# A change to a kernel

A Trainium2 kernel in raw Bass. Each change is traced through the code before it is run; then its result is given, and at the end why.

## The inputs

From the reference program:

~~~python
D_MODEL = 1024
BATCH = 1
SEQ = 256
DEPTH = 2
HEAD_DIM = 64
N_HEADS = 4
MIX_WIDTH = N_HEADS * HEAD_DIM
N_MIXERS = 4
ROPE_THETA = 500000.0
ROPE_FRACTION_DEN = 4
Q_BLOCK = 128
SPARSE_Q_BLOCK = 32
DIFF_DIM = HEAD_DIM // 2
MOBA_BLOCK = 256
MOBA_TOPK = 3
NSA_CMP_LEN = 32
NSA_CMP_STRIDE = 16
NSA_SLC_BLOCK = 64
NSA_TOPN = 16
NSA_WINDOW = 512
NSA_KV_DIM = HEAD_DIM
FFN_HIDDEN = -(-8 * D_MODEL // (3 * 256)) * 256
NEG_INF = -1e30
BIG = 1e30
RMS_EPS = 1e-6
IN_SPLITS = (MIX_WIDTH,) * 10 + (NSA_KV_DIM,) * 6 + (3 * N_HEADS,)
IN_COLS = sum(IN_SPLITS)
kernel_name = "hybrid_gated_sparse_attention_trunk"
_drawn_inputs = setup_inputs
def setup_inputs(seed: int = 0) -> dict:
    key = jax.random.key(seed)
    ks = jax.random.split(key, 21)
    D, L = D_MODEL, DEPTH
    def nrm(k, shape, scale):
        return jax.random.normal(k, shape, jnp.float32) * scale
    def gain(k, shape):
        return 1.0 + nrm(k, shape, 0.05)
    return {
        "x": nrm(ks[0], (BATCH, SEQ, D), 1.0),
        "attn_norm_g": gain(ks[1], (L, D)),
        "w_in": nrm(ks[2], (L, D, IN_COLS), D ** -0.5),
        "diff_qn_g": gain(ks[3], (L, DIFF_DIM)),
        "diff_kn_g": gain(ks[4], (L, DIFF_DIM)),
        "diff_lam": nrm(ks[5], (L, 4, DIFF_DIM), 0.1),
        "diff_subln_g": gain(ks[6], (L, HEAD_DIM)),
        "moba_qn_g": gain(ks[7], (L, HEAD_DIM)),
        "moba_kn_g": gain(ks[8], (L, HEAD_DIM)),
        "nsa_qn_g": gain(ks[9], (L, HEAD_DIM)),
        "nsa_kn_g": gain(ks[10], (L, 3, NSA_KV_DIM)),
        "nsa_cmp_pe": nrm(ks[11], (L, 2, NSA_CMP_LEN, NSA_KV_DIM), 0.1),
        "nsa_cmp_w": nrm(ks[12], (L, 2, NSA_CMP_LEN * NSA_KV_DIM, NSA_KV_DIM), (NSA_CMP_LEN * NSA_KV_DIM) ** -0.5),
        "w_gate": nrm(ks[13], (L, N_MIXERS, D, D), D ** -0.5),
        "b_gate": nrm(ks[14], (L, N_MIXERS, D), 0.01),
        "w_branch": nrm(ks[15], (L, N_MIXERS, MIX_WIDTH, D), MIX_WIDTH ** -0.5),
        "w_out": nrm(ks[16], (L, D, D), D ** -0.5),
        "ffn_norm_g": gain(ks[17], (L, D)),
        "w_ffn_gate": nrm(ks[18], (L, D, FFN_HIDDEN), D ** -0.5),
        "w_ffn_up": nrm(ks[19], (L, D, FFN_HIDDEN), D ** -0.5),
        "w_ffn_down": nrm(ks[20], (L, FFN_HIDDEN, D), FFN_HIDDEN ** -0.5),
    }
def setup_inputs(seed=0):
    import zlib
    import numpy as np
    out = dict(_drawn_inputs(seed))
    spreads = {}
    factors = {'moba_qn_g': 8.0, 'moba_kn_g': 8.0, 'nsa_qn_g': 6.484, 'nsa_kn_g': 7.597, 'b_gate': 8.0}
    for name, (base, spread) in spreads.items():
        noise = np.random.default_rng([zlib.crc32(name.encode()), seed]).standard_normal(out[name].shape)
        drawn = base * np.exp(spread * noise) if base else spread * noise
        out[name] = __import__('jax').numpy.asarray(drawn.astype(out[name].dtype))
    for name, factor in factors.items():
        out[name] = (out[name] * factor).astype(out[name].dtype)
    return out
~~~

## The kernel

This version passes the check below. Parts that the changes do not touch are left out, as marked.

~~~python
import math
from contextlib import ExitStack
import numpy as np
from concourse import mybir
ALU = mybir.AluOpType
ACT = mybir.ActivationFunctionType
AX = mybir.AxisListType
F32 = mybir.dt.float32
F32R = mybir.dt.float32r
BF16 = mybir.dt.bfloat16
U16 = mybir.dt.uint16
P = 128
SEQ, D_MODEL, DEPTH = 256, 1024, 2
NT = SEQ // P
KT = D_MODEL // P
H, HD = 4, 64
MIX = H * HD
# ... lines 18 to 24 stand in the diff
NEG = -1e30
SBQ, SBV, DFQ, DFK, DFV, MBQ, MBK, MBV, NSQ = (MIX * i for i in (0, 2, 3, 4, 5, 6, 7, 8, 9))
NKC = 10 * MIX
NKS, NVS, NKW, NVW, NGT = (NKC + HD * i for i in (2, 3, 4, 5, 6))
G_DQ, G_DK, G_MQ, G_MK, G_NQ, G_KC, G_KS, G_KW, G_SUB = 0, 32, 64, 128, 192, 256, 320, 384, 448
C_ID, C_TRI, C_ONE, C_R32, C_R64, C_CM, C_CZ, C_RC, C_REP, C_MK, C_END = 0, 128, 256, 384, 416, 480, 512, 544, 576, 704, 960
N_IN, N_GATE, N_FFN, N_DOWN = -(-IN_COLS // NC), 8, FFN // FC, FFN // P // 2
CHUNKS = ([("in", g, q) for g in range(N_IN) for q in range(4)]
# ... lines 33 to 40 stand in the diff
U_GATE, U_BR, U_OUT, U_FFN, U_DOWN = (next(n for n, c in enumerate(CHUNKS) if c[0] == k)
                                      for k in ("gate", "branch", "out", "ffn", "down"))
RESULTS = ([("proj", g) for g in range(N_IN)] + [("zg", g) for g in range(N_GATE)]
           + [("merge", (i, c)) for c in range(2) for i in range(4)] + [("xadd", ("out", c)) for c in range(2)]
           + [("act", j) for j in range(N_FFN)] + [("xadd", ("down", c)) for c in range(2)])
def bank_pair(l, step):
    return 2 * ((l * len(RESULTS) + RESULTS.index(step)) % 2)
EARLY = (-4, -3)
# ... lines 49 to 59 stand in the diff
    "Cdeal": 24, "Cjoin": 30, "Csm": (35, 35), "Cp": (35, 38), "Cpt": (38, 38, 39, 39), "Cpv": (41, 41), "Dc": 27,
    "cbuild": 29, "ck": 31, "cks": 31, "cv": 31, "kcprep": 32, "kct": 37, "cr": 35, "cs": 39, "cp": 39,
    "cpt": 43, "cpv": 45, "Ddeal": 31, "Djoin": 35, "Dsm": (41, 41, 46, 46), "Dp": (41, 41, 46, 47),
# ... lines 63 to 72 left out
def maps_of(mixer, n):
    if mixer == "B":
        rows = [slice(64 * (n % 2) + 32 * i, 64 * (n % 2) + 32 * i + 32) for i in range(2)]
        return 1, [(r, n // 2, 2 + n // 2) for r in rows]
    rows = [slice(64 * i, 64 * i + 64) for i in range(2)]
    if mixer == "D":
# ... lines 79 to 86 stand in the diff
}
def steps():
    at = {u: [] for u in range(NCH + 2)}
    def put(u, *step):
        at[u].append(step)
    for kp in range(KT // 2):
        put(PLAN["x"][kp], "pair", ("x", kp))
# ... lines 94 to 100 stand in the diff
        put(PLAN[name], "qk", name)
    for mixer in "CD":
        for kind in ("deal", "join"):
# ... lines 104 to 118 left out
    for kind in ("lambda", "subln", "ngate", "cbuild", "ck", "cv", "cks", "kcprep", "kct", "cr", "cs", "cp", "cpt", "cpv"):
# ... lines 120 to 122 left out
    for i in range(4):
        put(PLAN["sig"][i], "sig", i)
        for c in range(2):
            put(U_BR + 4 * c + i + 1, "merge", (i, c))
    for c in range(2):
# ... lines 128 to 137 stand in the diff
    if kind == "pair":
        return a[0] if a[0] in "oh" or a[1] else a[0] + "0"
    if kind in ("sm", "p", "pt", "pv"):
        return a[0] + kind
    if kind in ("z", "sp", "cum"):
# ... lines 143 to 151 left out
    now = STEPS[u]
    if l == 0:
        late = ("stats", "x")
        now = sorted([s for s in now if s != late] + [late] * (u == STATS_0), key=rank)
# ... lines 156 to 161 left out
ORDER = [s for u in range(NCH + 1) for s in STEPS[u]]
def keys(*kinds):
    return [s for s in ORDER if s[0] in kinds]
class Events:
    def __init__(self, sem, order, absent=0):
        self.sem, self.order, self.count, self.absent = sem, order, absent, absent
        self.place = {k: n for n, k in enumerate(order)}
    def at(self, layer, key):
        return layer * len(self.order) + self.place[key] + 1 - self.absent
    def now(self, key):
        assert self.order[self.count % len(self.order)] == key, (key, self.order[self.count % len(self.order)])
        self.count += 1
        return self.sem
TP, OB, S0, S1, IDLE = range(5)
def second(step):
    kind, a = step
# ... lines 178 to 180 left out
    kind, a = step
    return kind == "pt" and a[0] != "B" and a[1] % 2 == 1 and SLOT[step] % 4 != 0 and SLOT[step] < U_BR
def result_at(u):
    kind, a, b = CHUNKS[u]
# ... lines 185 to 187 left out
def banks_of(step):
    kind, a = step
# ... lines 190 to 195 left out
    if kind in ("qk", "pt", "kct", "cpt", "cr", "cks"):
        return (TP,)
    if kind in ("z", "cum", "sm"):
        return (S0, S1)
    if kind in ("ck", "cs"):
# ... lines 201 to 207 stand in the diff
    kind, a = step
    by_dve = kind in ("pair", "sm", "cs", "cv", "cr", "o")
    return "dve" if by_dve else "act"
BANK_STEPS = [s for s in ORDER if banks_of(s)]
BANK_USES = {b: [s for s in BANK_STEPS if b in banks_of(s) and s[0] != "cum"] for b in range(4)}
def e_of(step):
    kind, a = step
# ... lines 215 to 217 left out
    first = 4 + 2 * n if mixer == "D" and n < 2 else 2 * (n % 2)
# ... lines 219 to 221 left out
    kind, a = step
# ... lines 223 to 229 left out
def trunk_kernel(nc, x, x_t, w_in, w_gate, w_branch, w_out, w_ffn, w_ffn_down,
                 norm_g, gains, lam, cmp_pe, cmp_w, b_gate, const, masks, out):
    with ExitStack() as ctx:
        def sem(name):
            return ctx.enter_context(nc.semaphore(name))
        base = nc.sbuf_base + (-nc.sbuf_base) % 64
        top = [base]
        def place(name, shape, dt, at=None):
            size = int(np.prod(shape[1:])) * (2 if dt in (BF16, U16) else 4)
            offset = top[0] if at is None else at
            if at is None:
                top[0] += size + (-size) % 32
            return nc.alloc_sbuf_tensor_at(name, shape, dt, offset=offset)
# ... lines 243 to 246 left out
        xt = place("xt", [P, KT, 2, SEQ], F32R)
        xt_hi, xt_lo = (xt[:, :, i, :] for i in range(2))
        ot_hi = place("ot_hi", [P, KT, SEQ], F32R)
        ot_lo = place("ot_lo", [P, KT, SEQ], F32R)
        big = top[0]
        proj = place("proj", [P, NT, IN_COLS], F32)
        zg = place("zg", [P, NT, 4, D_MODEL], F32)
        zg_at = big + NT * IN_COLS * 4
        zg_at += (-zg_at) % 32
        end_big = top[0]
# ... lines 257 to 262 left out
        ht_hi = place("ht_hi", [P, FFN // P, SEQ], F32R, at=big)
        ht_lo = place("ht_lo", [P, FFN // P, SEQ], F32R, at=big + 4 * FFN // P * SEQ)
        assert big + 8 * FFN // P * SEQ <= end_big
        sq_dump = place("sq_dump", [P, NT, D_MODEL], F32, at=big)
        osb = place("osb", [P, NT, MIX], F32)
        kcdup = place("kcdup", [P, NT, 2, 2, HD], F32)
        bg = place("bg", [P, 2, D_MODEL], F32)
# ... lines 270 to 283 stand in the diff
        sp_at = top[0]
        eb = place("eb", [P, 4, 384], F32)
        sp_parts = place("sp_parts", [P, 2, 2, 384], F32R, at=sp_at)
# ... lines 287 to 313 left out
        sm = lambda a, n: small[:, a:a + n]
        xss, xr = sm(0, 2), {"x": sm(2, 2), "f": sm(4, 2)}
        half = sm(8, 32)
# ... lines 317 to 327 left out
        acc = [ctx.enter_context(nc.psum_tensor(f"acc{i}", [P, NC], F32)) for i in range(4)]
        att = ctx.enter_context(nc.psum_tensor("att", [P, 4, NC], F32))
        mask32 = eb[:, 0, 0:P]
        causal_add = cst[:, C_MK:C_MK + 2 * P]
        ident, negtri, negone = cst[:, C_ID:C_ID + P], cst[:, C_TRI:C_TRI + P], cst[:, C_ONE:C_ONE + P]
# ... lines 333 to 354 left out
        s_lo = sem("w_lo_ready")
        s_ch = sem("chunk_done")
# ... lines 357 to 359 left out
        att_done = Events(sem("att_done"), att_keys, absent=KT // 2)
        assert all(s[1][0] == "x" for s in att_keys[:KT // 2])
        read_act = Events(sem("att_read_act"), [s for s in BANK_STEPS if reader_of(s) == "act" and s[0] != "z"])
        read_dve = Events(sem("att_read_dve"), [s for s in BANK_STEPS if reader_of(s) == "dve"])
# ... lines 364 to 382 stand in the diff
        s_zc = sem("softplus_chain")
        s_kd = sem("kdup_ready")
        s_dve = sem("vector_chain")
        s_pool = sem("gpsimd_chain")
        s_phalf = sem("exponent_set")
        sub_sq = Events(sem("subln_squares"), keys("subln"))
        pool_done = Events(sem("gpsimd_done"), [s for s in ORDER if s[0] in (
            "stats", "prep", "kcprep", "subln") or (s[0] == "merge" and s[1] in POOL_ADDS)])
        def chunk(l, u):
            return l * NCH + u
        def weight(l, u):
# ... lines 394 to 399 left out
            if kind == "branch":
                return [(w_branch[l, a, :, b * NC:(b + 1) * NC], slice(0, NC))]
            if kind == "out":
                return [(w_out[l, 2 * a * P:(2 * a + 2) * P, b * NC:(b + 1) * NC], slice(0, NC))]
# ... lines 404 to 409 stand in the diff
            return in_cols(CHUNKS[u][1]) if CHUNKS[u][0] == "in" else NC
        def previous(l, uses, step):
            n = uses.index(step)
            return (l, uses[n - 1]) if n else ((l - 1, uses[-1]) if l else None)
        def e_free(engine, l, step):
            mine = e_of(step)[0]
            uses = [s for s in E_STEPS if set(e_of(s)[0]) & set(mine)]
            for e in mine:
                prev = previous(l, [s for s in uses if e in e_of(s)[0]], step)
                if prev:
                    engine.wait_ge(att_done.sem, att_done.at(prev[0], e_of(prev[1])[1]))
# ... lines 421 to 428 left out
        def _(sp):
            def load_chunk(n):
                l, u = divmod(n, NCH)
                if n >= RAW:
                    sp.wait_ge(s_lo, n - RAW + 1)
                for src, cols in weight(l, u):
                    src = src if CHUNKS[u][0] == "ffn" else src.rearrange("(k p) n -> p k n", p=P)
                    sp.dma_start(w_raw[:, n % RAW, :, cols], src).then_inc(s_raw[n % RAW], 16)
            def turn(l, mixer):
                sp.wait_ge(dealt.sem, dealt.at(l, ("deal", mixer)))
                prev = previous(l, keys("join"), ("join", mixer))
                if prev:
                    sp.wait_ge(joined.sem, joined.at(*prev))
# ... lines 442 to 447 stand in the diff
            sp.dma_start(w_raw[:, 0, 1, :], w_in[0, P:2 * P, 0:NC]).then_inc(s_raw[0], 16)
            load_xt(1)
            load_chunk(1)
            load_xt(2)
            load_chunk(2)
            load_xt(3)
# ... lines 454 to 460 stand in the diff
                        c, cols = u - 3, slice((u - 3) * NC, (u - 2) * NC)
                        sp.dma_start(xs[:, :, cols], x[0, :, cols].rearrange("(t p) d -> p t d", p=P)
                                     ).then_inc(s_x[c], 16)
                    if u == 4 and l == 0:
                        sp.dma_start(cst[:, :], const).then_inc(s_const, 16)
                        sp.dma_start(mask32, masks).then_inc(s_mask, 16)
                    if u == 8:
                        if l:
                            sp.wait_ge(pool_done.sem, pool_done.at(l - 1, ("stats", "f")))
                        sp.dma_start(gn[:, :], gains[l].partition_broadcast(P)).then_inc(s_small, 16)
                        sp.dma_start(lamb[:, :, :], lam[l].partition_broadcast(P)).then_inc(s_small, 16)
                        sp.dma_start(pet[:, :, :], cmp_pe[l]).then_inc(s_small, 16)
                    if u == 12:
                        if l:
                            sp.wait_ge(ht_lo_done.sem, ht_lo_done.at(l - 1, ("split", N_FFN - 1)))
                        sp.dma_start(cw[:, :, :, :], cmp_w[l]).then_inc(s_cw, 16)
                    if CHUNKS[u][0] == "gate" and CHUNKS[u][1] % 2 == 0 and CHUNKS[u][2] == 0:
                        i = CHUNKS[u][1] // 2
                        if i >= 2:
                            sp.wait_ge(dve_acc.sem, dve_acc.at(l, ("zg", 2 * i - 3)))
                        elif l:
# ... lines 482 to 488 stand in the diff
            sp.wait_ge(dve_acc.sem, dve_acc.at(DEPTH - 1, ("xadd", ("down", 0))))
            sp.dma_start(y[:, :, 0:NC], xs[:, :, 0:NC]).then_inc(s_out, 16)
            sp.wait_ge(s_tsum, 1)
            sp.dma_start(y[:, 0, NC:], xs[:, 0, NC:]).then_inc(s_out, 16)
            sp.wait_ge(dve_acc.sem, dve_acc.at(DEPTH - 1, ("xadd", ("down", 1))))
            sp.dma_start(y[:, 1, NC:], xs[:, 1, NC:]).then_inc(s_out, 16)
            sp.wait_ge(s_out, 48)
        @block.tensor
        def _(pe):
            def bank_free(l, step):
                for b in banks_of(step):
                    if b == IDLE:
                        n = RESULTS.index(IDLE_OF[step]) - 2
                        before = RESULTS[n]
                        ev = proj_out if before[0] == "proj" else dve_acc
                        pe.wait_ge(ev.sem, ev.at(l, before))
                        if IDLE_USES.index(step):
                            before = IDLE_USES[IDLE_USES.index(step) - 1]
                            ev = read_dve if second(before) else read_act
                            pe.wait_ge(ev.sem, ev.at(l, before))
                        continue
                    prev = previous(l, BANK_USES[b], step)
                    if prev:
                        before = ("cum", prev[1][1]) if prev[1][0] == "z" else prev[1]
                        ev = read_dve if reader_of(before) == "dve" else read_act
                        pe.wait_ge(ev.sem, ev.at(prev[0], before))
            def products(l, u):
                kind, a, b = CHUNKS[u]
                n = chunk(l, u)
                if n == 0:
                    pe.wait_ge(s_hi0, 1)
                else:
# ... lines 521 to 536 stand in the diff
                        "ffn": ("act", a), "down": ("xadd", ("down", b))}[kind]
                bank0 = bank_pair(l, step)
                g = l * len(RESULTS) + RESULTS.index(step) - 2
                if first and g >= 0:
                    ll, before = g // len(RESULTS), RESULTS[g % len(RESULTS)]
                    ev = proj_out if before[0] == "proj" else dve_acc
                    pe.wait_ge(ev.sem, ev.at(ll, before))
                for s in IDLE_USES if first else ():
                    if IDLE_OF[s] == step:
                        ev = read_dve if second(s) else read_act
# ... lines 547 to 569 stand in the diff
                if n < DEPTH * NCH - 1:
                    for k in range(2):
                        if n == 0 and k == 1:
# ... lines 573 to 575 left out
                    if src:
                        pe.wait_ge(read_dve.sem, read_dve.at(l, ("pair", src)))
# ... lines 578 to 580 left out
                    pe.wait_ge(s_lo, n + 1)
                    for t in range(NT):
                        for k in range(2):
                            mm = product(hi, wl, t, k, last=last and k == 1)
                    mm.then_inc(s_ch, 1)
                else:
                    pe.wait_ge(s_lo, n + 1)
                    for t in range(NT):
                        for k in range(2):
                            product(hi, wh, t, k)
                            product(hi, wl, t, k)
                            mm = product(lo, wh, t, k, last=k == 1)
                        mm.then_inc(s_tile if t < NT - 1 else s_ch, 1)
            def pair(l, step):
# ... lines 595 to 597 left out
                    pe.wait_ge(dve_acc.sem, dve_acc.at(l - 1, ("xadd", ("down", kp // 2))))
                if what == "f":
                    pe.wait_ge(dve_acc.sem, dve_acc.at(l, ("xadd", ("out", kp // 2))))
                if what == "m":
                    ev = merged_done if kp // 2 else pool_done
                    pe.wait_ge(ev.sem, ev.at(l, ("merge", (3, kp // 2))))
# ... lines 604 to 616 left out
                    pe.wait_ge(proj_out.sem, proj_out.at(l, ("proj", 0)))
# ... lines 618 to 620 left out
                    pe.wait_ge(act_misc.sem, act_misc.at(l, ("ngate", None)))
                else:
                    pe.wait_ge(pool_done.sem, pool_done.at(l, ("prep", name[0])))
# ... lines 624 to 673 left out
                pe.wait_ge(dve_misc.sem, dve_misc.at(l, ("sp", step[1])))
# ... lines 675 to 694 left out
            def times_v(l, step):
# ... lines 696 to 699 left out
                    pe.wait_ge(proj_out.sem, proj_out.at(l, ("proj", 1)))
                if m == 0 and mixer != "D":
                    bank_free(l, out_step(mixer))
                if mixer == "B":
                    pb, v0 = pt_slots(src)[0], DFV + m * HD
                    for t in range(NT):
                        dst = att[:, OB, t * MIX + m * HD:t * MIX + (m + 1) * HD]
                        for s in range(t + 1):
                            mm = pe.matmul(dst, ptb[:, pb, (t + s) * P:(t + s + 1) * P], proj[:, s, v0:v0 + HD],
                                           start=s == 0, stop=s == t, skip_group_check=True)
                else:
                    n, v0 = {"A": (m, SBV + 2 * m * HD), "C": (m, MBV + 2 * m * HD),
                             "D": (m // 2, (NVS, NVW)[m % 2])}[mixer]
                    for s in range(NT):
                        for i in range(2):
                            v = v0 if mixer == "D" else v0 + i * HD
                            mm = pe.matmul(att[i * HD:(i + 1) * HD, OB, n * SEQ + s * P:(n + 1) * SEQ], proj[:, s, v:v + HD],
# ... lines 717 to 719 left out
            def compress(l, step):
                bank_free(l, step)
                pe.wait_ge(dve_misc.sem, dve_misc.at(l, ("cbuild", None)))
                pe.wait_ge(s_cw, 16 * (l + 1))
                m, b = (0, S0) if step[0] == "ck" else (1, S1)
                for j in range(0, CMP_STRIDE, 4):
                    for i in range(4):
                        mm = pe.matmul(att[32 * i:32 * i + 32, b, 0:HD], cblk[:, m, j + i, :], cw[:, m, j + i, :],
                                       start=j == 0, stop=j == CMP_STRIDE - 4)
                mm.then_inc(att_done.now(step), 1)
# ... lines 730 to 734 left out
            for l in range(DEPTH):
                for u in range(NCH):
                    for ll, step in steps_at(l, u):
                        kind, a = step
# ... lines 739 to 750 stand in the diff
                            scores(l, step)
                        elif kind == "cum":
                            cumulate(l, step)
# ... lines 754 to 759 left out
                        elif kind == "cr":
                            bank_free(l, step)
                            pe.wait_ge(read_dve.sem, read_dve.at(l, ("cv", None)))
                            pe.matmul(att[:, TP, 0:HD], cst[:, C_REP:C_REP + P], vcs[:, :], start=True, stop=True
                                      ).then_inc(att_done.now(step), 1)
# ... lines 765 to 771 left out
                            pe.wait_ge(pool_done.sem, pool_done.at(l, ("kcprep", None)))
# ... lines 773 to 776 left out
                            pe.wait_ge(read_act.sem, read_act.at(l, ("kct", None)))
# ... lines 778 to 794 left out
        def _(act):
# ... lines 796 to 833 left out
            def qk_copy(l, step):
# ... lines 835 to 838 left out
                        act.wait_ge(dve_misc.sem, dve_misc.at(l - 1, ("cbuild", None)))
# ... lines 840 to 843 left out
                act.activation(qkt[name[0] in "BD"][:, m:m + 2, :].rearrange("p m t -> p (m t)"), att[:, TP, :], copy,
                               scale=HD ** -0.5 if name == "Aq" else 1.0).then_inc(read_act.now(step), 1)
# ... lines 846 to 852 left out
            def exps(l, step):
# ... lines 854 to 862 left out
                ins.then_inc(act_misc.now(step), 1)
            softplus_chain = [0]
            def do(l, step):
                kind, a = step
                if kind == "proj":
                    act.wait_ge(s_ch, chunk(l, 4 * a + 4))
                    if a == 0:
                        act.wait_ge(pool_done.sem, pool_done.at(l, ("stats", "x")))
                    N = in_cols(a)
                    for t in range(NT):
                        ins = act.activation(proj[:, t, a * NC:a * NC + N], acc[bank_pair(l, step) + t][:, 0:N],
# ... lines 874 to 898 stand in the diff
                    if a == "x" and l == 0:
                        for landed in s_x:
                            act.wait_ge(landed, 16)
                    else:
                        prev = (l - 1, ("xadd", ("down", 1))) if a == "x" else (l, ("xadd", ("out", 1)))
                        act.wait_ge(dve_acc.sem, dve_acc.at(*prev))
                    for t in range(NT):
                        ins = act.activation(sq_dump[:, t, :], xs[:, t, :], ACT.Square, accum_out=xss[:, t:t + 1])
                    ins.then_inc(act_misc.now(step), 1)
                elif kind == "lambda":
                    act.wait_ge(lam_sums.sem, lam_sums.at(l, step))
                    act.activation(lexp, lsum, ACT.Exp).then_inc(act_misc.now(step), 1)
# ... lines 911 to 935 left out
                        act.wait_ge(att_done.sem, att_done.at(l - 1, ("cpv", None)))
# ... lines 937 to 939 left out
                    act.wait_ge(proj_out.sem, proj_out.at(l, ("proj", {"B": 2, "C": 3, "D": 5}[a])))
                    if a != "B":
                        act.wait_ge(dve_misc.sem, dve_misc.at(l, ("prep", {"C": "B", "D": "C"}[a])))
# ... lines 943 to 986 left out
                    act.wait_ge(dve_acc.sem, dve_acc.at(l, ("zg", 2 * a + 1)))
# ... lines 988 to 1015 left out
        def _(dve):
# ... lines 1017 to 1048 left out
            def do(l, step):
# ... lines 1050 to 1060 left out
                elif kind == "merge":
                    i, c = a
                    dve.wait_ge(s_ch, chunk(l, U_BR + 4 * c + i + 1))
                    dve.wait_ge(act_misc.sem, act_misc.at(l, ("sig", i)))
# ... lines 1065 to 1067 left out
                        dve.wait_ge(pool_done.sem, pool_done.at(l, ("merge", before)))
                    if a == (1, 1):
                        dve.wait_ge(pool_done.sem, pool_done.at(l, ("merge", (3, 0))))
# ... lines 1071 to 1074 left out
                    if a == (3, 1):
                        dve.wait_ge(dve_acc.sem, dve_acc.at(l, step))
                        dve.wait_ge(pool_done.sem, pool_done.at(l, ("merge", (2, c))))
# ... lines 1078 to 1080 left out
                elif kind == "xadd":
                    what, c = a
# ... lines 1083 to 1088 left out
                    dve.wait_ge(s_ch, chunk(l, CHUNKS.index(("out", 3, c) if what == "out" else ("down", N_DOWN - 1, c)) + 1))
                    cols = slice(c * NC, (c + 1) * NC)
                    for t in range(first_tile, NT):
# ... lines 1092 to 1117 stand in the diff
                    dve.wait_ge(s_small, 48 * (l + 1))
                    lv = lamb[:, :, :].rearrange("p (a b) d -> p a b d", b=2)
                    lp = rot_l[:, :].rearrange("p (a d) -> p a d", a=2)
                    settled(dve.tensor_tensor(lp, lv[:, :, 0, :], lv[:, :, 1, :], ALU.mult))
                    dve.tensor_reduce(lsum, lp, AX.X, ALU.add).then_inc(lam_sums.now(step), 1)
                    dve.wait_ge(act_misc.sem, act_misc.at(l, step))
                    settled(dve.tensor_tensor(nlam, lexp[:, 1:2], lexp[:, 0:1], ALU.subtract))
                    dve.tensor_scalar(nlam, nlam, -lam_init(l), None, ALU.add).then_inc(dve_misc.now(step), 1)
                elif kind == "prep":
                    dve.wait_ge(act_misc.sem, act_misc.at(l, step))
# ... lines 1128 to 1166 left out
                    dve.wait_ge(act_misc.sem, act_misc.at(l, ("sm", a)))
# ... lines 1168 to 1233 left out
                    dve.wait_ge(act_misc.sem, act_misc.at(l, ("cs", None)))
# ... lines 1235 to 1262 left out
        def _(pool):
# ... lines 1264 to 1298 left out
            for l in range(DEPTH):
                for u in range(NCH):
                    for step in STEPS[u]:
# ... lines 1302 to 1305 left out
                        elif kind == "prep":
# ... lines 1307 to 1322 left out
                            ins.then_inc(pool_done.now(step), 1)
                            pool.wait_ge(pool_done.sem, pool_done.at(l, step))
                        elif kind == "deal":
# ... lines 1326 to 1330 left out
                            for t in range(NT):
                                for src, c0, c1 in srcs:
                                    ins = pool.tensor_copy(halves_in[:, t, :, c0:c1],
# ... lines 1334 to 1340 stand in the diff
                                dst = qkt[a == "D"][:, :, t * P:(t + 1) * P].bitcast(U16)
                                ins = pool.tensor_copy(dst.rearrange("p m (q s) -> p m q s", s=2),
                                                       halves_t[:, t, :, :, :].rearrange("p s m q -> p m q s"))
                            ins.then_inc(joined.now(step), 1)
                        elif kind == "kcprep":
# ... lines 1346 to 1353 left out
                            rotate(v, tables, r, bufs).then_inc(pool_done.now(step), 1)
                            pool.wait_ge(pool_done.sem, pool_done.at(l, step))
                        elif kind == "subln":
                            pool.wait_ge(read_dve.sem, read_dve.at(l, ("o", "B")))
# ... lines 1358 to 1360 left out
                            pool.tensor_tensor(osq[:, :, :], ob, ob, ALU.mult).then_inc(sub_sq.now(step), 1)
# ... lines 1362 to 1365 left out
                            settled(pool.tensor_tensor(obv, obv, obr.rearrange("p (t h) -> p t h", t=NT).unsqueeze(3)
                                                       .to_broadcast([P, NT, H, HD]), ALU.mult))
                            for t in range(NT):
                                ins = pool.tensor_tensor(obv[:, t, :, :], obv[:, t, :, :], gn[:, G_SUB:G_SUB + HD].unsqueeze(1)
# ... lines 1370 to 1382 stand in the diff
                                pool.wait_ge(pool_done.sem, pool_done.at(l, ("merge", (a[0] - 1, a[1]))))
                            cols, half_ = (slice(c * NC, (c + 1) * NC) for c in (a[1], a[0] % 2))
                            pool.tensor_tensor(merged[:, :, cols], merged[:, :, cols], prod[:, :, half_], ALU.add
                                               ).then_inc(pool_done.now(step), 1)
# ... lines 1387 to 1415 left out
def kernel(x, attn_norm_g, w_in, diff_qn_g, diff_kn_g, diff_lam, diff_subln_g, moba_qn_g, moba_kn_g,
# ... lines 1417 to 1420 left out
    L = DEPTH
    arr = lambda a: np.ascontiguousarray(a)
    columns = lambda g: np.asarray(g).reshape(L, KT, P).transpose(0, 2, 1)
# ... lines 1424 to 1431 stand in the diff
        "lam": np.asarray(diff_lam),
        "cmp_pe": np.asarray(nsa_cmp_pe).reshape(L, 2, 2, CMP_STRIDE, HD).transpose(0, 2, 4, 1, 3)
                    .reshape(L, P, 2, CMP_STRIDE),
# ... lines 1435 to 1448 left out
~~~

## The check

Each version is built for the chip and then run in the instruction-level simulator with its race detector on. The run must end, and the outputs must be finite and agree with the reference within bounds. A version can fail by a data race, a semaphore race, a deadlock, NaN or inf, wrong values, a read of memory that it has not written, or a refusal by the build. The simulator fills memory that was never written with NaN and refuses most reads of bytes that still belong to an earlier tile.

## Change 1, to the kernel above

~~~diff
--- before.py
+++ after.py
@@ -18,7 +18,7 @@
 DD = HD // 2
 IN_COLS = 10 * MIX + 6 * HD + 3 * H
 FFN = 2816
-FC = 128
+FC = 256
 NC = 512
 CMP_LEN, CMP_STRIDE, NCMP = 32, 16, 15
 EPS = 1e-6
@@ -33,8 +33,8 @@
           + [("gate", g, q) for g in range(N_GATE) for q in range(4)]
           + [("branch", i, c) for c in range(2) for i in range(4)]
           + [("out", q, c) for q, c in ((0, 0), (1, 0), (0, 1), (2, 0), (3, 0), (1, 1), (2, 1), (3, 1))]
-          + [("ffn", j, q) for j, q in ((0, 0), (1, 0), (0, 1), (1, 1))]
-          + [("ffn", j, q) for j in range(2, N_FFN) for q in range(2)]
+          + [("ffn", j, q) for half in range(2) for j in range(2) for q in (2 * half, 2 * half + 1)]
+          + [("ffn", j, q) for j in range(2, N_FFN) for q in range(4)]
           + [("down", j, c) for c in range(2) for j in range(N_DOWN)])
 NCH = len(CHUNKS)
 POOL_ADDS = (1, 0), (2, 0), (3, 0), (1, 1), (2, 1)
@@ -49,11 +49,11 @@
 WARM_UP = 12
 RAW, WR, LEAD = 4, 4, 2
 STATS_0 = 3
-TURN_AT = {33: "C", 40: "D"}
+TURN_AT = {33: "C", 40: "D"} | {CHUNKS.index(("ffn", j, 3)) + 9: j for j in range(N_FFN)}
 def in_cols(g):
     return min(NC, IN_COLS - g * NC)
 PLAN = {
-    "rows": 4, "stats": 1, "lambda": 14, "x": (0, 0, 1, 2), "f": (-2, -1, 1, 1), "m": (-1, -1, 2, 3),
+    "stats": 1, "stats_f": 3, "lambda": 14, "x": (0, 0, 1, 2), "f": (-2, -1, 2, 3), "m": (-1, -1, 2, 3),
     "sig": (49, 53, 57, 57), "o": (22, 44, 44, 58), "subln": 38, "prep": (13, 18, 25), "ngate": 25, "Aq": 6,
     "Ak": 7, "Az": (9, 14), "Asp": (9, 14), "Acum": (13, 17), "Apv": (21, 21), "Bq": 19, "Bk": 20,
     "Bsm": (21, 21, 27, 27), "Bp": (21, 24, 27, 29), "Bpt": (24, 27, 29, 32), "Bpv": (27, 29, 33, 35), "Bo": 36,
@@ -79,8 +79,8 @@
         return 1, [(r, n // 2, 2 + n % 2) for r in rows]
     return 0, [(r, n, 2 + n) for r in rows]
 RANK = {
-    "x0": 0, "f0": 0, "m0": 0, "proj": 4, "zg": 4, "merge": 2, "xadd": 0.5, "act": 4, "silu": 4, "hid": 4.5,
-    "split": 5, "rows": 1, "Acum": 5.5, "Dp": 6, "cpv": 3.5, "sig": 4.5, "Cpv": 3, "cbuild": 1.5, "kct": 2,
+    "x0": 0, "f0": 0, "m0": 0, "proj": 4, "zg": 4, "merge": 2, "xadd": 0.5, "act": 4,
+    "split": 5, "Acum": 5.5, "Dp": 6, "cpv": 3.5, "sig": 4.5, "Cpv": 3, "cbuild": 1.5, "kct": 2,
     "x": 0.5, "Asp": 6, "Bpv": 4.5, "ck": 1, "cv": 1.5, "cs": 3.5, "prep": 0.5, "Csm": 3, "Dpv": 4.5,
     "lambda": 2.5, "stats": 1.5, "subln": 6, "Bsm": 4, "Bpt": 6, "ngate": 1.5, "Cp": 3.5, "kcprep": 2, "f": 4,
     "Bp": 5.5,
@@ -94,7 +94,7 @@
         put(U_FFN + PLAN["f"][kp], "pair", ("f", kp))
         put(U_OUT + PLAN["m"][kp], "pair", ("m", kp))
     put(PLAN["stats"], "stats", "x")
-    put(U_FFN + PLAN["stats"], "stats", "f")
+    put(U_FFN + PLAN["stats_f"], "stats", "f")
     for g in range(N_IN):
         put(4 * g + 4, "proj", g)
     for name in ("Aq", "Ak", "Bq", "Bk", "Dc"):
@@ -128,10 +128,9 @@
         put(CHUNKS.index(("out", 3, c)) + 1, "xadd", ("out", c))
         put(U_DOWN + N_DOWN * (c + 1), "xadd", ("down", c))
     for j in range(N_FFN):
-        done = CHUNKS.index(("ffn", j, 1)) + 1
-        for n, kind in ((0, "act"), (2, "silu"), (2, "hid"), (3, "split")):
+        done = CHUNKS.index(("ffn", j, 3)) + 1
+        for n, kind in ((0, "act"), (0, "hdeal"), (3, "hjoin"), (6, "split")):
             put(done + n, kind, j)
-    put(U_FFN + PLAN["rows"], "rows", None)
     return {u: sorted(s, key=rank) for u, s in at.items()}
 def name_of(step):
     kind, a = step
@@ -201,7 +200,7 @@
         return (S0,)
     if kind == "cv":
         return (S1,)
-    if kind in ("o", "rows"):
+    if kind == "o":
         return (OB,)
     return ()
 def reader_of(step):
@@ -270,14 +269,14 @@
         big2 = top[0]
         cw = place("cw", [P, 2, CMP_STRIDE, HD], F32)
         eb_more = place("eb_more", [P, 4, 384], F32, at=big2)
-        gate_up = place("gate_up", [P, 2, 2, SEQ], F32, at=big2)
-        silu = place("silu", [P, 2, SEQ], F32, at=big2 + 16 * SEQ)
-        hid = place("hid", [P, 2, SEQ], F32, at=big2 + 24 * SEQ)
-        assert big2 + 32 * SEQ <= top[0]
-        rows_at = big + 8 * FFN // P * SEQ
-        rows = place("rows", [P, SEQ], F32, at=rows_at)
-        spread = place("spread", [P, NT, P], F32, at=rows_at + 4 * SEQ)
-        assert rows_at + 8 * SEQ <= end_big
+        silu = place("silu", [P, 2, NT, FC], F32, at=big2)
+        hid = place("hid", [P, 2, NT, FC], F32, at=big2 + 16 * FC)
+        assert big2 + 32 * FC <= top[0]
+        tail = big + 8 * FFN // P * SEQ
+        hid_halves = place("hid_halves", [P, 2, NT, 2, FC], U16, at=tail)
+        hid_halves_t = place("hid_halves_t", [P, 2, NT, 2, 2, P], U16, at=tail + 16 * FC)
+        hid_t = place("hid_t", [P, 2, SEQ], F32, at=tail + 32 * FC)
+        assert tail + 40 * FC <= end_big
         qkt = [place(f"qkt{i}", [P, 4, SEQ], F32) for i in range(2)]
         kct = place("kct", [P, 2, 16], F32)
         kcvt = place("kcvt", [P, 2, SEQ], F32)
@@ -364,19 +363,19 @@
         hi_done = Events(sem("hi_done"), keys("pair"))
         ht_hi_done = Events(sem("ht_hi_done"), keys("split"))
         ht_lo_done = Events(sem("ht_lo_done"), keys("split"))
-        halves = Events(sem("gate_up_first_parts"), keys("act"))
-        scaled = Events(sem("gate_up_scaled"), keys("act"))
-        hid_done = Events(sem("hid_done"), keys("hid"))
-        spread_done = Events(sem("rstd_spread"), keys("rows"))
+        silu_done = Events(sem("silu_done"), keys("act"))
+        hid_dealt = Events(sem("hid_dealt"), keys("hdeal"))
+        hid_joined = Events(sem("hid_joined"), keys("hjoin"))
         proj_out = Events(sem("proj_read"), keys("proj"))
         act_misc = Events(sem("scalar_small"), [s for s in ORDER if s[0] in (
-            "stats", "lambda", "prep", "ngate", "kcprep", "cs", "sig", "silu", "sm")])
+            "stats", "lambda", "prep", "ngate", "kcprep", "cs", "sig", "sm")])
         dve_acc = Events(sem("acc_read_dve"), keys("zg", "merge", "xadd", "act"))
         dve_misc = Events(sem("vector_small"), [s for s in ORDER if s[0] in (
             "lambda", "prep", "ngate", "kcprep", "subln", "cbuild", "p", "sp", "cp")])
         dealt = Events(sem("halves_dealt"), keys("deal"))
         joined = Events(sem("qkt_joined"), keys("join"))
         s_turn = sem("halves_transposed")
+        s_hturn = [sem(f"hid_halves_transposed{i}") for i in range(2)]
         merged_done = Events(sem("merged_done"), [("merge", (3, 1))])
         cs_max = Events(sem("cs_max_done"), keys("cs"))
         lam_sums = Events(sem("lambda_sums"), keys("lambda"))
@@ -404,6 +403,10 @@
             if kind == "ffn":
                 return [(w_ffn[l, a, b], slice(0, NC))]
             return [(w_ffn_down[l, 2 * a * P:(2 * a + 2) * P, b * NC:(b + 1) * NC], slice(0, NC))]
+        def turned(l, what):
+            if what in ("C", "D"):
+                return 16 * NT * (2 * l + "CD".index(what) + 1)
+            return 16 * NT * (l * len(range(what % 2, N_FFN, 2)) + what // 2 + 1)
         def raw_value(n):
             return 16 * (n // RAW + 1)
         def width(u):
@@ -442,6 +445,14 @@
                 for t in range(NT):
                     sp.dma_start_transpose(halves_t[:, t, :, :, :].rearrange("p s m q -> p (s m) q"),
                                            halves_in[:, t, :, :].rearrange("p s c -> p (s c)")).then_inc(s_turn, 16)
+            def turn_hid(l, j):
+                sp.wait_ge(hid_dealt.sem, hid_dealt.at(l, ("hdeal", j)))
+                if j > 1:
+                    sp.wait_ge(hid_joined.sem, hid_joined.at(l, ("hjoin", j - 2)))
+                for t in range(NT):
+                    sp.dma_start_transpose(hid_halves_t[:, j % 2, t, :, :, :].rearrange("p s k q -> p (s k) q"),
+                                           hid_halves[:, j % 2, t, :, :].rearrange("p s c -> p (s c)")
+                                           ).then_inc(s_hturn[j % 2], 16)
             def load_xt(kp):
                 sp.dma_start(xt_raw[:, 2 * kp:2 * kp + 2, :], x_t[:, 2 * kp:2 * kp + 2, :]).then_inc(s_xt[kp], 16)
             load_xt(0)
@@ -454,7 +465,7 @@
             for l in range(DEPTH):
                 for u in range(NCH):
                     if u in TURN_AT:
-                        turn(l, TURN_AT[u])
+                        (turn if TURN_AT[u] in ("C", "D") else turn_hid)(l, TURN_AT[u])
                     if chunk(l, u) > 2:
                         load_chunk(chunk(l, u))
                     if u in (3, 4) and l == 0:
@@ -482,7 +493,7 @@
                             sp.wait_ge(dve_acc.sem, dve_acc.at(l - 1, ("zg", 2 * i + 5)))
                         sp.dma_start(bg[:, i % 2, :], b_gate[l, i].partition_broadcast(P)
                                      ).then_inc(s_bg[i % 2], 16)
-                    if u == U_FFN + 6 and l + 1 < DEPTH:
+                    if u == U_FFN + 12 and l + 1 < DEPTH:
                         sp.wait_ge(read_dve.sem, read_dve.at(l, ("pair", ("f", KT // 2 - 1))))
                         sp.dma_start(gt[:, :], norm_g[l + 1]).then_inc(s_gt, 16)
             y = out[0].rearrange("(t p) d -> p t d", p=P)
@@ -521,16 +532,16 @@
                     pe.wait_ge(s_hi, n + 1)
                 N = width(u)
                 first, last = {"in": (b == 0, b == 3), "gate": (b == 0, b == 3), "branch": (True, True),
-                               "out": (a == 0, a == 3), "ffn": (b == 0, b == 1),
+                               "out": (a == 0, a == 3), "ffn": (b == 0, b == 3),
                                "down": (a == 0, a == N_DOWN - 1)}[kind]
                 hi, lo, k0 = {"branch": (ot_hi, ot_lo, 2 * a), "out": (xt_hi, xt_lo, 2 * a),
                               "down": (ht_hi, ht_lo, 2 * a)}.get(kind, (xt_hi, xt_lo, 2 * b))
-                src = {"in": ("x", b) if a == 0 else None, "ffn": None, "gate": None,
+                src = {"in": ("x", b) if a == 0 else None, "ffn": ("f", b) if a == 0 else None, "gate": None,
                        "branch": ("o", a) if b == 0 else None, "out": ("m", a) if b == 0 else None,
                        "down": None}[kind]
                 if kind == "down" and b == 0:
-                    pe.wait_ge(ht_hi_done.sem, ht_hi_done.at(l, ("split", 2 * a + 1)))
-                    pe.wait_ge(ht_lo_done.sem, ht_lo_done.at(l, ("split", 2 * a + 1)))
+                    pe.wait_ge(ht_hi_done.sem, ht_hi_done.at(l, ("split", a)))
+                    pe.wait_ge(ht_lo_done.sem, ht_lo_done.at(l, ("split", a)))
                 if src:
                     pe.wait_ge(hi_done.sem, hi_done.at(l, ("pair", src)))
                 step = {"in": ("proj", a), "gate": ("zg", a), "branch": ("merge", (a, b)), "out": ("xadd", ("out", b)),
@@ -547,23 +558,6 @@
                         pe.wait_ge(ev.sem, ev.at(l, s))
                 wh = w_hi[:, n % WR, :, :]
                 wl = w_lo[:, n % WR, :, :]
-                if kind == "ffn":
-                    wh4, wl4 = (w.rearrange("p a (b c) -> p (a b) c", b=2) for w in (wh, wl))
-                    for k in range(4):
-                        if a == 0 and k % 2 == 0:
-                            ready = ("pair", ("f", 2 * b + k // 2))
-                            pe.wait_ge(hi_done.sem, hi_done.at(l, ready))
-                            pe.wait_ge(read_dve.sem, read_dve.at(l, ready))
-                        for i in range(2):
-                            pe.matmul(acc[bank0 + i][:, :], wh4[:, k, i * FC:(i + 1) * FC],
-                                      xt[:, 4 * b + k, :, :].rearrange("p i t -> p (i t)"), start=first and k == 0, stop=False)
-                    pe.wait_ge(s_lo, n + 1)
-                    for k in range(4):
-                        for i in range(2):
-                            mm = pe.matmul(acc[bank0 + i][:, 0:SEQ], wl4[:, k, i * FC:(i + 1) * FC], xt_hi[:, 4 * b + k, :],
-                                           start=False, stop=last and k == 3)
-                    mm.then_inc(s_ch, 1)
-                    return
                 def product(x_part, w_part, t, k, first=False, last=False):
                     return pe.matmul(acc[bank0 + t][:, 0:N], x_part[:, k0 + k, t * P:(t + 1) * P], w_part[:, k, 0:N],
                                      start=first, stop=last)
@@ -739,12 +733,6 @@
                         if kind == "pair":
                             if own_transpose(step) and (ll or a[0] != "x"):
                                 pair(ll, step)
-                        elif kind == "rows":
-                            bank_free(ll, step)
-                            pe.wait_ge(spread_done.sem, spread_done.at(ll, step))
-                            for t in range(NT):
-                                mm = pe.matmul(att[:, OB, t * P:(t + 1) * P], spread[:, t, :], ident, start=True, stop=True)
-                            mm.then_inc(att_done.now(step), 1)
                         elif kind == "qk":
                             qk(l, step)
                         elif kind in ("z", "sm"):
@@ -874,25 +862,20 @@
                                              copy, scale=xr["x"][:, t:t + 1])
                     ins.then_inc(proj_out.now(step), 1)
                 elif kind == "act":
-                    act.wait_ge(s_ch, chunk(l, CHUNKS.index(("ffn", a, 1)) + 1))
+                    act.wait_ge(s_ch, chunk(l, CHUNKS.index(("ffn", a, 3)) + 1))
+                    if a == 0:
+                        act.wait_ge(pool_done.sem, pool_done.at(l, ("stats", "f")))
                     if a > 1:
-                        act.wait_ge(hid_done.sem, hid_done.at(l, ("hid", a - 2)))
+                        act.wait_ge(dve_acc.sem, dve_acc.at(l, ("act", a - 2)))
                     elif l:
                         act.wait_ge(s_cw, 16 * (l + 1))
-                    for i in range(2):
-                        ins = act.activation(gate_up[:, a % 2, i, :], acc[bank_pair(l, step) + i][:, 0:SEQ], copy)
-                    ins.then_inc(halves.now(step), 1)
-                elif kind == "silu":
-                    act.wait_ge(scaled.sem, scaled.at(l, ("act", a)))
-                    if a > 1:
-                        act.wait_ge(hid_done.sem, hid_done.at(l, ("hid", a - 2)))
-                    act.activation(silu[:, a % 2, :], gate_up[:, a % 2, 0, :], ACT.Silu).then_inc(act_misc.now(step), 1)
+                    for t in range(NT):
+                        ins = act.activation(silu[:, a % 2, t, :], acc[bank_pair(l, step) + t][:, 0:FC], ACT.Silu,
+                                             scale=xr["f"][:, t:t + 1])
+                    ins.then_inc(silu_done.now(step), 1)
                 elif kind == "split":
-                    act.wait_ge(hid_done.sem, hid_done.at(l, ("hid", a)))
-                    act.activation(ht_hi[:, a, :], hid[:, a % 2, :], copy).then_inc(ht_hi_done.now(step), 1)
-                elif kind == "rows":
-                    act.wait_ge(att_done.sem, att_done.at(l, step))
-                    act.activation(rows[:, :], att[:, OB, 0:SEQ], copy).then_inc(read_act.now(step), 1)
+                    act.wait_ge(hid_joined.sem, hid_joined.at(l, ("hjoin", a)))
+                    act.activation(ht_hi[:, 2 * a:2 * a + 2, :], hid_t[:, :, :], copy).then_inc(ht_hi_done.now(step), 1)
                 elif kind == "pair":
                     pair_hi(l, step)
                 elif kind == "stats":
@@ -1092,26 +1075,19 @@
                         ins = dve.tensor_tensor(xs[:, t, cols], acc[bank_pair(l, step) + t][:, :], xs[:, t, cols], ALU.add)
                     ins.then_inc(dve_acc.now(step), 1)
                 elif kind == "act":
-                    dve.wait_ge(halves.sem, halves.at(l, step))
-                    for i in range(2):
-                        ins = dve.tensor_tensor(gate_up[:, a % 2, i, :], acc[bank_pair(l, step) + i][:, SEQ:],
-                                                gate_up[:, a % 2, i, :], ALU.add)
+                    dve.wait_ge(silu_done.sem, silu_done.at(l, step))
+                    if a > 1:
+                        dve.wait_ge(hid_dealt.sem, hid_dealt.at(l, ("hdeal", a - 2)))
+                    for t in range(NT):
+                        ins = dve.scalar_tensor_tensor(out=hid[:, a % 2, t, :], in0=acc[bank_pair(l, step) + t][:, FC:],
+                                                       scalar=xr["f"][:, t:t + 1], in1=silu[:, a % 2, t, :],
+                                                       op0=ALU.mult, op1=ALU.mult)
                     ins.then_inc(dve_acc.now(step), 1)
-                elif kind == "hid":
-                    dve.wait_ge(act_misc.sem, act_misc.at(l, ("silu", a)))
-                    if a > 1:
-                        dve.wait_ge(ht_hi_done.sem, ht_hi_done.at(l, ("split", a - 2)))
-                        dve.wait_ge(ht_lo_done.sem, ht_lo_done.at(l, ("split", a - 2)))
-                    dve.tensor_tensor(hid[:, a % 2, :], silu[:, a % 2, :], gate_up[:, a % 2, 1, :], ALU.mult
-                                      ).then_inc(hid_done.now(step), 1)
                 elif kind == "split":
                     dve.wait_ge(ht_hi_done.sem, ht_hi_done.at(l, step))
-                    dve.tensor_tensor(ht_lo[:, a, :], hid[:, a % 2, :], ht_hi[:, a, :].bitcast(F32), ALU.subtract
+                    dve.tensor_tensor(ht_lo[:, 2 * a:2 * a + 2, :], hid_t[:, :, :],
+                                      ht_hi[:, 2 * a:2 * a + 2, :].bitcast(F32), ALU.subtract
                                       ).then_inc(ht_lo_done.now(step), 1)
-                elif kind == "rows":
-                    dve.wait_ge(pool_done.sem, pool_done.at(l, ("stats", "f")))
-                    dve.tensor_copy(spread[:, :, :], xr["f"].unsqueeze(2).to_broadcast([P, NT, P])
-                                    ).then_inc(spread_done.now(step), 1)
                 elif kind == "pair":
                     pair_lo(l, step)
                 elif kind == "lambda":
@@ -1334,7 +1310,7 @@
                                                            src[:, t, :].bitcast(U16).rearrange("p (c s) -> p s c", s=2))
                             ins.then_inc(dealt.now(step), 1)
                         elif kind == "join":
-                            pool.wait_ge(s_turn, 32 * (2 * l + "CD".index(a) + 1))
+                            pool.wait_ge(s_turn, turned(l, a))
                             last = {"C": ("z", PAIRS["A"] - 1), "D": ("sm", ("B", PAIRS["B"] - 1))}[a]
                             pool.wait_ge(att_done.sem, att_done.at(l, last))
                             for t in range(NT):
@@ -1370,13 +1346,21 @@
                                                          .to_broadcast([P, H, HD]), ALU.mult)
                             ins.then_inc(pool_done.now(step), 1)
                             pool.wait_ge(pool_done.sem, pool_done.at(l, step))
-                        elif kind == "act":
-                            pool.wait_ge(dve_acc.sem, dve_acc.at(l, step))
-                            if a == 0:
-                                pool.wait_ge(read_act.sem, read_act.at(l, ("rows", None)))
-                            for i in range(2):
-                                ins = pool.tensor_tensor(gate_up[:, a % 2, i, :], gate_up[:, a % 2, i, :], rows[:, :], ALU.mult)
-                            ins.then_inc(scaled.now(step), 1)
+                        elif kind == "hdeal":
+                            pool.wait_ge(dve_acc.sem, dve_acc.at(l, ("act", a)))
+                            for t in range(NT):
+                                ins = pool.tensor_copy(hid_halves[:, a % 2, t, :, :],
+                                                       hid[:, a % 2, t, :].bitcast(U16).rearrange("p (c s) -> p s c", s=2))
+                            ins.then_inc(hid_dealt.now(step), 1)
+                        elif kind == "hjoin":
+                            pool.wait_ge(s_hturn[a % 2], turned(l, a))
+                            if a:
+                                pool.wait_ge(ht_lo_done.sem, ht_lo_done.at(l, ("split", a - 1)))
+                            for t in range(NT):
+                                dst = hid_t[:, :, t * P:(t + 1) * P].bitcast(U16)
+                                ins = pool.tensor_copy(dst.rearrange("p k (q s) -> p k q s", s=2),
+                                                       hid_halves_t[:, a % 2, t, :, :, :].rearrange("p s k q -> p k q s"))
+                            ins.then_inc(hid_joined.now(step), 1)
                         elif kind == "merge" and a in POOL_ADDS:
                             pool.wait_ge(dve_acc.sem, dve_acc.at(l, step))
                             if a[0] > 1:
@@ -1424,8 +1408,8 @@
     const, masks = constants()
     arrays = {
         "x": x, "x_t": np.asarray(x)[0].T.reshape(KT, P, SEQ).transpose(1, 0, 2), "w_in": w_in, "w_gate": w_gate, "w_branch": w_branch, "w_out": w_out,
-        "w_ffn": np.stack([np.asarray(w).reshape(L, 2, 4, P, N_FFN, FC) for w in (w_ffn_gate, w_ffn_up)], axis=6)
-                   .transpose(0, 4, 1, 3, 2, 6, 5).reshape(L, N_FFN, 2, P, 2, NC), "w_ffn_down": w_ffn_down,
+        "w_ffn": np.stack([np.asarray(w).reshape(L, 4, 2, P, N_FFN, FC) for w in (w_ffn_gate, w_ffn_up)], axis=6)
+                   .transpose(0, 4, 1, 3, 2, 6, 5).reshape(L, N_FFN, 4, P, 2, NC), "w_ffn_down": w_ffn_down,
         "norm_g": np.concatenate([columns(attn_norm_g), columns(ffn_norm_g)], axis=2),
         "gains": np.concatenate([np.asarray(a).reshape(L, -1) for a in (
             diff_qn_g, diff_kn_g, moba_qn_g, moba_kn_g, nsa_qn_g, nsa_kn_g, diff_subln_g)], axis=1),
~~~

### Trace

1. The diff, in order.
 - FC 128→256, so N_FFN = 2816/256 = 11.
 - The `ffn` chunks take four q each, still 44; j 0 and 1 are interleaved.
 - TURN_AT gains 11 turns; PLAN moves `f` to (-2,-1,2,3) and `stats` for f to U_FFN+3; `rows` goes.
 - RANK loses names; `silu`, `hid` and `rows` give way to `hdeal`, `hjoin`, with `split` at done+6; OB loses `rows`.
 - SBUF: `silu`, `hid` at big2; `hid_halves`, `hid_halves_t`, `hid_t` at tail.
 - Semaphores: silu_done, hid_dealt, hid_joined, s_hturn[2] replace four.
 - `turned`, `turn_hid`; the gt load moves to U_FFN+12.
 - PE: ffn goes through the common products, and `down` a waits for split a.
 - ACT, DVE and Pool bodies for act, hdeal, hjoin and split change, as does the host layout of w_ffn.

2. Weights. The host reshapes to (L, 4, 2, P, 11, 256), stacks on axis 6 and transposes to (L, j, q, P, k, 2, 256). Row = 256q+128k+p; `w_ffn[l, a, b]` is [P, 2, 512] with gate in columns 0:256 and up in 256:512. PE uses `k0` = 2b, so k runs 0..7. Down chunk a takes `k0 = 2 * a` and rows 256a onward, and split a writes ht blocks 2a and 2a+1. The indices agree.

3. Chunk order and xt. Offsets from U_FFN: (0,0)0 (0,1)1 (1,0)2 (1,1)3 (0,2)4 (0,3)5 (1,2)6 (1,3)7, then 4j+q. Pairs f 0..3 stand at -2, -1, 2, 3, and out (3,1) is at -1. Is xt read before its pair? `"ffn": ("f", b) if a == 0` waits hi_done, and `read_dve.at(l, ("pair", src))` covers the low half. The j=1 chunks follow the j=0 chunks of the same q on PE, so those waits cover them too.

4. Accumulator banks. RESULTS shrinks from 48 to 37 entries, so pairs flip in layer 1. Does a wait assume even length? `g = l * len(RESULTS) + RESULTS.index(step) - 2` is global: layer 1's proj 0 has g = 35, xadd down 0, which had the same parity. Act 0 (index 24) follows xadd out 0 (22), and act 1 follows xadd out 1. Down 0 (35) waits for act 9, down 1 for act 10. The address of an IDLE transposition is in lines left out; the visible waits are per layer. Two open groups, act 0 and act 1, lie in different banks, so `first_mm` of one does not clear the other's bits (the Trainium skill's PSUM page: one bank × quadrant is cleared).

5. PSUM readers. ACT reads `[:, 0:FC]`, DVE reads `[:, FC:]` of the same bank. DVE waits `silu_done.at(l, step)`, so they never overlap, and PE reuses the bank after dve_acc. `scalar_tensor_tensor` has one PSUM tensor, one SBUF tensor and a [P,1] fp32 scalar, and the PSUM page allows one PSUM tensor input on VectorE. Is `xr["f"]` written first? ACT waits `("stats", "f")` at a = 0; stats is at +3, act 0 at +6; DVE inherits it through silu_done. The value is silu(r·gate)·(r·up), right for a norm factored out of the product.

6. Space. silu is 2·2·256·4 = 4096 bytes, hid the same: 8192 = 32·FC, exactly the size of cw. tail = big+45056; halves 4096, turned halves 4096, hid_t 2048, ending at 55296. proj 23648 + zg 32768 gives 56416 for end_big, so the assertion holds with 1120 bytes left.

7. Aliases. tail covers zg's t=1 rows from byte 5024 to 15264. Can Pool overwrite zg before a merge reads it? `hdeal` waits dve_acc act a, behind every merge on DVE, an in-order queue. Sig writes precede those merges. In layer 1 zg is written after xadd down, behind `ht_lo_done.at(l, ("split", a))` up to 10, hence behind every hjoin and every transpose. cw for layer 1 waits split N_FFN-1 = 10, after hid and silu were read. Act 0 writing over cw is behind PE's compress through s_ch.

8. The new ring, slot a%2. silu a waits dve_acc act a-2. hid a waits `hid_dealt` a-2. hid_halves a is written after Pool, in program order, ran hjoin a-2, which waited for that transpose: hjoin 0 at +9, hdeal 2 at +12; hjoin 1 at +11, hdeal 3 at +16. hid_halves_t waits hid_joined j-2. hid_t waits ht_lo_done a-1, and that follows ACT's read through ht_hi_done.

9. Semaphore values. Parity 0 has 6 turns a layer, parity 1 has 5; each adds 32. `turned(0,10)` = 32·6 = 192; `turned(1,0)` = 32·7 = 224; `turned(1,1)` = 32·6 = 192. Could turn j+2 fill turn j's count? It is issued only after joined j, which needed the full count. Neighbouring turns use different semaphores. All transposes issue from SP, one stream. C still gets 32(2l+1).

10. Transposition. Input [128 tokens, (s c)] = 512 columns with c = 128k+q; the output's block (s k) holds [q, token]. hjoin reads `p s k q -> p k q s` and stores pairs into fp32 words at [q, k, token]. hid_t has feature 256a+128k+q, which is what split copies. Offsets are multiples of 32 bytes. The uint16 copies are integer-exact.

11. Deadlock. done: 6, 8, 12, 16, ..., 44. hjoin at done+3, split done+6, SP turn at done+8. Reaching turn T requires load T-1, hence s_lo of chunk T-5 = done+3. With LEAD 2 that split appears to belong to step done+1, ahead of both hjoin and split on any engine. Critical trip: Pool's hjoin 1 (+11) waits for split 0 (+12), which needs hjoin 0 (+9) and, before it on ACT, act 2 with chunk 11. Chunk 11 needs act 0 out of the bank and weights from about +9. ACT's chunk 14 needs load 14, after turn 0, which needs hid_dealt 0 (+6). No cycle. Last trip: turn 10 at +52 = U_DOWN+8, below NCH; split 10 at U_DOWN+6; down (10,0) at U_DOWN+10.

12. Remaining places. gt at +12 waits pair f 3 at +3. Without `rows`, OB's next user waits on the preceding OB reader through BANK_USES. Ranks for hdeal and hjoin rely on a default in an unprinted line; `deal` and `join` have no printed rank either.

13. Weighing: no fault survives. The riskiest access is the DMA write to hid_halves_t beside Pool's read, closed by `sp.wait_ge(hid_joined.sem, hid_joined.at(l, ("hjoin", j - 2)))`. The flip of bank pairs under unprinted lines remains the doubt. The forecast is a pass.

Verdict before the run: it passes the check (chance of passing: 85 in 100).

### Result

The version passed the check. It also gave the right result on a Trainium2 chip.

## Why change 1 passed

A near version failed with a semaphore race:

~~~text
SemaphoreRace: Pool (I-8714) waits for semaphore $143 halves_transposed >= 96, which can be met by SP (I-306) (incremented it to 80), SP (I-307) (incremented it to 96) and also by SP (I-307) (incremented it to 96), SP (I-313) (incremented it to 112): on hardware the wait may pass after either.
~~~

From that version to this one:

~~~diff
--- before.py
+++ after.py
@@ -376,4 +376,5 @@
         joined = Events(sem("qkt_joined"), keys("join"))
         s_turn = sem("halves_transposed")
+        s_hturn = [sem(f"hid_halves_transposed{i}") for i in range(2)]
         merged_done = Events(sem("merged_done"), [("merge", (3, 1))])
         cs_max = Events(sem("cs_max_done"), keys("cs"))
@@ -404,5 +405,7 @@
             return [(w_ffn_down[l, 2 * a * P:(2 * a + 2) * P, b * NC:(b + 1) * NC], slice(0, NC))]
         def turned(l, what):
-            return 16 * NT * (l * len(TURN_AT) + list(TURN_AT.values()).index(what) + 1)
+            if what in ("C", "D"):
+                return 16 * NT * (2 * l + "CD".index(what) + 1)
+            return 16 * NT * (l * len(range(what % 2, N_FFN, 2)) + what // 2 + 1)
         def raw_value(n):
             return 16 * (n // RAW + 1)
@@ -449,5 +452,6 @@
                 for t in range(NT):
                     sp.dma_start_transpose(hid_halves_t[:, j % 2, t, :, :, :].rearrange("p s k q -> p (s k) q"),
-                                           hid_halves[:, j % 2, t, :, :].rearrange("p s c -> p (s c)")).then_inc(s_turn, 16)
+                                           hid_halves[:, j % 2, t, :, :].rearrange("p s c -> p (s c)")
+                                           ).then_inc(s_hturn[j % 2], 16)
             def load_xt(kp):
                 sp.dma_start(xt_raw[:, 2 * kp:2 * kp + 2, :], x_t[:, 2 * kp:2 * kp + 2, :]).then_inc(s_xt[kp], 16)
@@ -1350,5 +1354,5 @@
                             ins.then_inc(hid_dealt.now(step), 1)
                         elif kind == "hjoin":
-                            pool.wait_ge(s_turn, turned(l, a))
+                            pool.wait_ge(s_hturn[a % 2], turned(l, a))
                             if a:
                                 pool.wait_ge(ht_lo_done.sem, ht_lo_done.at(l, ("split", a - 1)))
~~~

The place where it could most easily have broken is the completion count of the new transposes. In `turn_hid`, turn 1 waits only for `hid_dealt` 1, and Pool runs hdeal 1 (+8) before hjoin 0 (+9), so turns 0 and 1 can be in flight together.

In the near version every turn added to `halves_transposed`. C, D and turn 0 end at 32, 64 and 96, and Pool's hjoin 0 waited for 96. SP (I-306) and (I-307), to 80 and 96, are by this count the two transposes of turn 0; (I-313), to 112, is likely the first of turn 1. The message says the wait can be met by either pairing.

The rule comes from the message and from the Trainium skill's DMA page: engines finish independently, so when two DMAs in flight share a semaphore, the later one's early increments can fill the earlier one's count. Then hjoin would read bytes of `hid_halves_t` that have not landed; that failure on a chip was not run.

This version keeps the two apart by `.then_inc(s_hturn[j % 2], 16)` and `pool.wait_ge(s_hturn[a % 2], turned(l, a))`. Turns j and j+2 share a semaphore, but turn j+2 first waits for `hid_joined.at(l, ("hjoin", j - 2))`, as that line names it, and that join needed the full count. C and D keep `s_turn`, ordered by the `joined` wait in `turn`.

The trace in hindsight. Step 9 decided it: parity semaphores, with turn j+2 issued only after join j needed the full count. Its values recount: 192, 224 and 192. Pool's program order, which step 8 uses within a layer, carries this across the layer boundary too, since Pool runs hjoin 10 before the next layer's hdeal 0.

Step 13 ranks the overwrite of `hid_halves_t` as riskiest; the `hid_joined` wait it quotes is also what keeps equal-parity counts apart.

Step 4 left the idle transposition's address to lines left out, step 11 guessed at the effect of LEAD, and step 12 relied on an unprinted rank default. The pass settles these for the check, and the chip run gave the right result there.

To carry over. When new DMAs join a completion semaphore, check for each wait whether a later DMA on that semaphore can be issued before the awaited one has fully landed; here one semaphore per slot, with the reuse gated on the consumer, closes it.
